# A change to a kernel

A Trainium2 kernel in raw Bass. Each change is traced through the code before it is run; then its result is given, and at the end why.

## The inputs

From the reference program:

~~~python
D_MODEL = 1024
BATCH = 1
SEQ = 512
DEPTH = 1
N_HEADS = 8
HEAD_DIM = D_MODEL // (2 * N_HEADS)
V_DIM = 2 * HEAD_DIM
ATT_QK_WIDTH = N_HEADS * 2 * HEAD_DIM
ATT_V_WIDTH = N_HEADS * V_DIM
ROPE_DIM = HEAD_DIM // 4
ROPE_THETA = 500000.0
Q_BLOCK = 128
POOL_WINDOWS = (2, 4, 8, 16)
N_POOL_GROUPS = 4
POOL_GROUP_IN = 128
POOL_WIDTH = N_POOL_GROUPS * POOL_GROUP_IN
POOL_GROUP_OUT = D_MODEL // N_POOL_GROUPS
N_BRANCHES = 2
D_FF = 4 * D_MODEL
IN_WIDTH = 2 * ATT_QK_WIDTH + ATT_V_WIDTH + POOL_WIDTH + N_BRANCHES * D_MODEL
RMS_EPS = 1e-6
SB_HEADS = 8
SB_HEAD_DIM = 64
SB_WIDTH = SB_HEADS * SB_HEAD_DIM
CONV_WIDTH = D_MODEL // 2
CONV_K = 3
MEM_LEN = 256
MEM_HEADS = 4
MEM_HEAD_DIM = D_MODEL // MEM_HEADS
FFN_HIDDEN = -(-8 * D_MODEL // (3 * 256)) * 256
EPS = 1e-6
IN_SPLITS = (SB_WIDTH, SB_WIDTH, SB_WIDTH, CONV_WIDTH, CONV_WIDTH, CONV_WIDTH, D_MODEL, D_MODEL)
IN_WIDTH_2 = sum(IN_SPLITS)
_drawn_inputs = setup_inputs
def setup_inputs(seed=0):
    out = dict(first_inputs(seed))
    for name, value in second_inputs(seed + 1).items():
        if name != "x":
            out[name + "_2"] = value
    return out
def setup_inputs(seed=0):
    import zlib
    import numpy as np
    out = dict(_drawn_inputs(seed))
    spreads = {}
    factors = {'lam_k1': 3.373,
     'lam_q2': 3.578,
     'subln_g': 5.017,
     'norm_mem_q_2': 8.0,
     'norm_mem_kv_2': 7.405,
     'norm_ffn_2': 8.0}
    for name, (base, spread) in spreads.items():
        noise = np.random.default_rng([zlib.crc32(name.encode()), seed]).standard_normal(out[name].shape)
        drawn = base * np.exp(spread * noise) if base else spread * noise
        out[name] = __import__('jax').numpy.asarray(drawn.astype(out[name].dtype))
    for name, factor in factors.items():
        out[name] = (out[name] * factor).astype(out[name].dtype)
    return out
~~~

## The kernel

This version passes the check below. Parts that the changes do not touch are left out, as marked.

~~~python
import math
from contextlib import ExitStack
import numpy as np
import concourse.bass as bass
from concourse import mybir
F32 = mybir.dt.float32
F32R = mybir.dt.float32r
I32 = mybir.dt.int32
ALU = mybir.AluOpType
ACT = mybir.ActivationFunctionType
AX = mybir.AxisListType.X
P = 128
S = 512
D = 1024
EPS = 1e-6
HEAD = 64
# ... lines 17 to 34 left out
ROT = slice(48, 80)
NRAW, NW = 3, 3
TABLES = {ACT.Exp: ("exp_and_others", "natural_log_exp_and_others"), ACT.Tanh: ("exp_and_others",),
          ACT.Ln: ("natural_log_exp_and_others",), ACT.Sigmoid: ("sigmoid_and_others",), ACT.Sin: ("trig_and_small",),
          ACT.Silu: ("silu_and_others",)}
ORDER_A = ("q0 k0 q1 k1 q2 k2 q3 k3 u0 a0 b0 q4 k4 q5 k5 w0 u1 a1 b1 q6 k6 q7 k7 w1 a2 b2 u2 a3 b3 a4 u3 w2 b4 a5 b5 "
# ... lines 41 to 59 stand in the diff
SLOTS, AHEAD = 10, 6
SUM_AT, ADDED, EARLY = (0, 1, 2, 5), 1, 7
PLACES = (0, 3, 1, 2, 0, 2, 0, 1)
HALF_S = S // 2
# ... lines 64 to 67 left out
FIRST = 288
PARTS = (slice(0, FIRST), slice(FIRST, S))
WIDTHS = (FIRST, S - FIRST)
ADDS = (("mlp", 7), *(("attn", k) for k in range(1, 8)))
ROWS = 2
def plan():
    u = [("va0", 0, 512), ("va", (0, 0), 512)]
    u += [("va", (h, kp), 1024) for h in range(2) for kp in range(4) if (h, kp) != (0, 0)]
    for kind, i in HEADS_A:
# ... lines 77 to 156 left out
        sums = ("sums", key, None, max(behind, self.plain_held[3]) if side == 0 else behind)
# ... lines 158 to 163 left out
class Order:
# ... lines 165 to 168 left out
        self.clock, self.jobs = 0, {}
# ... lines 170 to 191 left out
        while step not in self.emitted and not any(step in steps for steps in self.chains):
# ... lines 193 to 197 left out
        assert step in self.emitted, step
    def later(self, n, *step, first=False):
        at = self.jobs.setdefault(self.clock + n, [])
        at.insert(0 if first else len(at), step)
    def tick(self):
        self.clock += 1
        for step in self.jobs.pop(self.clock - 1, ()):
# ... lines 205 to 216 left out
        for q, (name, n, part, _) in enumerate(self.items):
# ... lines 218 to 328 left out
        for part in range(2):
# ... lines 330 to 379 left out
    def build(self):
# ... lines 381 to 401 left out
        for k in (6, 7):
            self.put("add", "attn", k - 1)
# ... lines 404 to 406 left out
        self.put("add", "attn", 7)
        self.put("acc_hi", "attn")
        self.put("acc_lo", "attn")
        self.v_gemm("va", 0, 4, {(3, 0): [("lam",)], (3, 2): [("norm", "attn")]}, ahead=(NW, NW, NW, NW - 1))
        between = {(0, 1): [("cols", "attn"), *(("vev", "va", 0, m) for m in range(4))]}
# ... lines 412 to 417 left out
        self.v_gemm("va", 1, 4, between, ahead=(NW - 1, NW, NW, NW))
        for n, tick in enumerate((0, 1, 3)):
            self.later(tick, "angles", n)
        self.later(5, "sines")
        for m in range(4):
            self.later(2 + m, "vev", "va", 1, m)
        self.heads_a()
        self.close_a()
        self.mlp()
        self.block_b()
        self.memory()
# ... lines 429 to 446 stand in the diff
    def rotate(self, p):
        if p > 0:
            self.later(1, "rot_in", p)
        if p == 0:
            for n, kind in ((2, "rot_raw"), (2, "rot_shuf"), (3, "rot_sin"), (3, "rot_add"), (4, "rot_hi"), (3, "rot_lo"),
                            (3, "rot_out"), (4, "rot_back")):
                self.later(n, kind, p)
        else:
            kinds = ("rot_raw", "rot_shuf", "rot_sin", "rot_add", "rot_hi", "rot_lo", "rot_out")
            for n, kind in enumerate(kinds):
                self.later(2 + n, kind, p)
    def heads_a(self):
        done, gated = {}, {}
        for n, (kind, i) in enumerate(HEADS_A):
            if n == FIRST_A:
                done = self.attention_a(self.clock + WAIT_A)
            if kind in ("q", "k"):
                w = int(kind == "k")
                self.gemm(kind, i, ("qk", i, w))
                self.later(0, "qk", i, w)
                if i == 1:
                    for j in ((0, 1), (2, 3))[w]:
                        self.later(1, "rot_first", j)
# ... lines 470 to 671 left out
        step = ("residual", "om", 0)
# ... lines 673 to 678 left out
        step = ("residual", "om", 1)
# ... lines 680 to 699 left out
        step = ("res_half", n, half)
# ... lines 701 to 771 left out
    def tally(self, *kinds, each=1, but=()):
        n, at = 0, {}
        for step in self.steps:
            if step[0] in kinds and step not in but:
                n += each
                at[step] = n
        return at
    def before(self, *kinds):
        prev, at = None, {}
        for step in self.steps:
# ... lines 782 to 785 left out
def program(nc, a, out):
    order = Order()
    steps, units, unit_of, turn_of, freed_by = order.steps, order.units, order.unit_of, order.turn_of, order.freed_by
    tally, before = order.tally, order.before
# ... lines 790 to 794 left out
    with ctx:
# ... lines 796 to 804 left out
        X = sb("X", [P, 8, S])
        T = sb("T", [P, 8, S])
# ... lines 807 to 811 left out
        QK = sb("QK", [P, 2, 8, S], F32R)
        QKh, QKl = QK[:, 0, :, :], QK[:, 1, :, :]
        WTh, WTl = sb("WTh", [P, 4, S], F32R), sb("WTl", [P, 4, S], F32R)
        ID = sb("ID", [P, P])
        ONE = sb("ONE", [P, P], F32R)
        MSK = sb("MSK", [P, S])
        GN = sb("GN", [P, N_GAIN])
        SM = sb("SM", [P, 28])
        CNT = sb("CNT", [P, N_CNT])
        G = pb("G", [P, 2, S])
        SC = pb("SC", [P, 2, S])
        TP = pb("TP", [P, 2, S])
        O = pb("O", [P, S])
        M = pb("M", [P, S])
# ... lines 826 to 831 left out
        NM = SM[:, 12:16]
# ... lines 833 to 845 left out
        SCm = SC[:, :, :].rearrange("p a (b m) -> p (a b) m", b=2)
        zbuf = [(MGh, MGl), (XGh, XGl)]
        fbuf = [(MGh, MGl), (XGh, XGl)]
        merged = [(QKh, QKl, k) for k in range(4)] + [(Vh, Vl, k) for k in range(4)]
# ... lines 850 to 853 left out
            return {6: COS, 7: X[:, 2, :]}.get(h, (X[:, 2, :], RB[:, :])[h % 2])
        def pooled(h):
            return X[:, 4 + h % 2, :]
        def head_of(h):
# ... lines 858 to 872 stand in the diff
                return WTh[:, s, :], WTl[:, s, :]
            at = slice(s % 2 * S, s % 2 * S + c)
            return WH[:, (s - 4) // 2, at], WL[:, (s - 4) // 2, at]
        def item_tile(q):
            name, n, part, c = items[q]
            if name == "f2" and n >= HALVED:
                at = slice((n - HALVED) * 768 + part * S, (n - HALVED) * 768 + part * S + c)
                return LASTh[:, at], LASTl[:, at]
            s = (q + 6) % SLOTS
            if s < 6:
                at = slice(s % 2 * S, s % 2 * S + c)
# ... lines 884 to 891 left out
        def blocks_before(p, g):
            return 4 * p + GROUPS[g][0]
        def turned_of(c):
            return ((WTh[:, :, :], WTl[:, :, :]), (QK[:, 0, 4:8, :], QK[:, 1, 4:8, :]))[c]
        def stacked(p):
            s, v = 2 * (p % 2), 4 + 2 * (p % 2)
            return ((Vh[:, v, :], Vl[:, v, :]), (QKh[:, s + 1, :], Vh[:, v + 1, :]), (QKl[:, s + 1, :], Vl[:, v + 1, :]))
# ... lines 899 to 920 left out
        SEVEN = ("t1", "t2", "b11", "t3", "b21", "b22", "t4")
# ... lines 922 to 934 left out
        d_gain, d_id, d_lam, d_f, d_pos, d_mask, d_cnt, d_mem, d_out = (sem(f"d_{n}") for n in (
# ... lines 936 to 950 left out
        sq_hi, sq_lo = sem("sq_hi"), sem("sq_lo")
# ... lines 952 to 957 left out
        for step in steps:
# ... lines 959 to 963 left out
        COL = tally("cols")
        lam_prod, lam_sum, lam_exp, lam_done = sem("lam_prod"), sem("lam_sum"), sem("lam_exp"), sem("lam_done")
        v_bank, v_hi, v_lo = sem("v_bank"), sem("v_hi"), sem("v_lo")
        VEV = tally("vev")
        VB, n = {}, 0
        for name, halves, banks in (("va", 2, 4), ("vb", 1, 4), ("vm", 2, 2)):
# ... lines 970 to 975 left out
        QKN = tally("qk")
# ... lines 977 to 980 left out
        PDH, PDL = tally("diff_hi"), tally("diff_lo")
        WIN_END, n = {}, 0
        for g, w in enumerate(POOL_W):
            n += 2 * (w.bit_length() - 1) + 3
            WIN_END[g] = n
        wp_first, y_done = sem("wp_first"), sem("y_done")
        WP = tally("wp")
        sa_done, sa_max, sa_exp = sem("sa_done"), sem("sa_max"), sem("sa_exp")
        SA = tally("scores_a")
        wa_inv, wa_second, wa_done = sem("wa_inv"), sem("wa_second"), sem("wa_done")
        WA = tally("weights_a")
        turned, wt_hi, wt_lo = sem("turned"), sem("wt_hi"), sem("wt_lo")
        TURN = tally("turn_a")
        pv_done = sem("pv_done")
        PV = tally("pv_a")
        o_sq, ss_done, ss_ln, rs_done, op_done, eps_set = (sem(n) for n in (
            "o_sq", "ss_done", "ss_ln", "rs_done", "op_done", "eps_set"))
        PVA, POST = tally("pv_a"), tally("ss_a")
        y_gated, mr_first, mr_done, mg_hi, mg_lo = (sem(n) for n in ("y_gated", "mr_first", "mr_done", "mg_hi", "mg_lo"))
        M_BEFORE = before("wp", "ss_a")
        MXO, MXY, MRG, MRH, MRL = (tally(n) for n in ("mix_o", "mix_y", "sum_a", "sum_hi", "sum_lo"))
        z_done, z_hi, z_lo = sem("z_done"), sem("z_hi"), sem("z_lo")
        UP, n = {}, 0
        for step in steps:
# ... lines 1005 to 1008 left out
        Z_ACT = tally("relu_a", "relu_b", "square_a", "square_b")
        fin_a = sem("fin_a")
        FINA = tally("final_a")
# ... lines 1012 to 1015 left out
        QKB = tally("qk_b")
# ... lines 1017 to 1055 left out
        def taken(name, n, part=1):
# ... lines 1057 to 1072 left out
        def outputs(n, half):
            w, base = WIDTHS[half], 8 * FIRST * half
# ... lines 1075 to 1081 left out
        def _(e):
            cst = a["cst"]
            for step in steps:
# ... lines 1085 to 1106 left out
                elif kind == "load" and arg[0] > 0:
                    _, v, third, behind = places.loads[arg[0]]
                    name, i, c = units[v]
                    if (name, i) == ("va", (0, 0)):
                        src = a["va"][0, 0][:, S:2 * S]
                    elif name in ("va", "vb", "vm"):
                        src = a[name][i[0], i[1]]
                    else:
                        src = a[name][i]
# ... lines 1116 to 1118 left out
                    e.dma_start(raw_tile(third)[:, 0:c], src).then_inc(LOADED[third], 16)
# ... lines 1120 to 1141 left out
                elif kind == "stack":
# ... lines 1143 to 1148 left out
                    if w == 0:
                        e.dma_start(q[0][c0].bitcast(F32), QKh[c0, s, :].bitcast(F32)).then_inc(d_qs, 16)
                        e.dma_start(q[0][c1].bitcast(F32), QKl[c0, s, :].bitcast(F32)).then_inc(d_qs, 16)
                        e.dma_start(q[1][c0].bitcast(F32), QKh[c1, s, :].bitcast(F32)).then_inc(d_qs, 16)
                        e.dma_start(q[1][c1].bitcast(F32), QKl[c1, s, :].bitcast(F32)).then_inc(d_qs, 16)
                    else:
                        e.dma_start(kh[1][c0].bitcast(F32), QKh[c1, s, :].bitcast(F32)).then_inc(d_ks, 16)
                        e.dma_start(kl[1][c0].bitcast(F32), QKl[c1, s, :].bitcast(F32)).then_inc(d_ks, 16)
                        e.dma_start(kh[1][c1].bitcast(F32), QKh[c1, s, :].bitcast(F32)).then_inc(d_ks, 16)
                        e.dma_start(kl[1][c1].bitcast(F32), QKl[c1, s, :].bitcast(F32)).then_inc(d_ks, 16)
                        e.wait_ge(d_ks, BEFORE[d_ks.name] + 64 * (p + 1))
                        e.dma_start(kh[0][c1].bitcast(F32), QKh[c0, s, :].bitcast(F32)).then_inc(d_ks0, 16)
                        e.dma_start(kl[0][c1].bitcast(F32), QKl[c0, s, :].bitcast(F32)).then_inc(d_ks0, 16)
                elif kind == "consts":
                    e.dma_start(ID[:, :], cst[:, K_ID:K_ID + P]).then_inc(d_id, 16)
# ... lines 1164 to 1166 left out
                    e.dma_start(MSK[:, :], cst[:, K_MA:K_MA + S]).then_inc(d_mask, 16)
# ... lines 1168 to 1192 left out
                elif kind == "rot_out":
                    p = arg[0]
                    e.wait_ge(r_hi, p + 1)
                    e.wait_ge(r_lo, p + 1)
                    for j in range(2 if p == 0 else 4):
# ... lines 1198 to 1204 stand in the diff
                elif kind == "mem_load":
                    e.wait_ge(tb_done, TB["turn_b", 3, 2])
                    e.dma_start(T[:, 0:4, :], a["mem"]).then_inc(d_mem, 16)
                elif kind == "out":
# ... lines 1209 to 1213 left out
        def _(e):
            def mm(dst, st, mv, start=False, stop=False):
                return e.matmul(dst, st, mv, start=start, stop=stop, skip_group_check=True)
# ... lines 1217 to 1259 left out
            def g_bank(g):
                if g < 2:
                    e.wait_ge(v_lo, VEV["vev", "va", 0, g])
# ... lines 1263 to 1266 left out
            def m_bank(step):
                last = M_BEFORE[step]
                if last is None:
                    e.wait_ge(v_lo, VEV["vev", "va", 0, 3])
# ... lines 1271 to 1274 left out
            def chunks(u, g, k0, k1):
                name, i, width = units[u]
                dst = SC[:, 0, :] if g == SPARE else G[:, g % 2, 0:MEM] if name == "km" else G[:, g % 2, :]
                if k0 == 0:
                    if g == SPARE:
                        e.wait_ge(sa_max, 2 * SA["scores_a", 7, 3] - 1)
# ... lines 1281 to 1327 left out
            for step in steps:
# ... lines 1329 to 1376 left out
                elif kind == "seventh":
# ... lines 1378 to 1382 left out
                    bank = (OM[n % 2], TP[:, 0, :], SC[:, n % 2, :], TP[:, 1, :], SC[:, n % 2, :], OM[n % 2], TP[:, 1, :])[j]
                    bank = bank[:, 0:HALF_S]
                    if j == 0:
# ... lines 1386 to 1389 left out
                        elif second:
                            e.wait_ge(ms_done, NRM["norm", "mlp" if mid else "ffn"])
                        else:
# ... lines 1393 to 1399 stand in the diff
                            e.wait_ge(seven_dve, SEVEN_DVE["w_less", pairs[n - 1]])
                    elif j == 2:
                        if first and mid:
                            e.wait_ge(g_empty, EMPTY["residual", "wo", 2])
                        elif second and mid:
                            e.wait_ge(sa_max, 2 * SA["scores_a", 7, 3])
# ... lines 1406 to 1409 left out
                    elif j == 3:
                        if first and mid:
                            e.wait_ge(wt_lo, TURN["turn_a", 7, 3])
# ... lines 1413 to 1421 left out
                    for kt in range(4):
                        at = slice(kt * P, (kt + 1) * P)
# ... lines 1424 to 1488 left out
                elif kind == "lam":
                    e.wait_ge(lam_prod, 1)
                    e.matmul(SC[:, 0, 0:2], ONEF[0:HEAD, :], LP, start=True, stop=True).then_inc(lam_sum, 1)
                elif kind == "norm":
# ... lines 1493 to 1495 left out
                    if ("acc_hi", arg[0]) in SQH:
                        e.wait_ge(sq_hi, SQH["acc_hi", arg[0]])
                        mm(norm_bank(arg[0]), ONE[:, :], SQh, start=True)
                        e.wait_ge(sq_lo, SQH["acc_hi", arg[0]])
# ... lines 1500 to 1509 left out
                elif kind == "cols":
                    if arg[0] == "attn":
                        e.wait_ge(r_done, NRM["norm", "attn"])
                        e.wait_ge(d_id, 16)
# ... lines 1514 to 1516 left out
                    for m in range(4):
                        t = mm(bank[:, m:m + 1], RB[:, m * P:(m + 1) * P], ID[:, 0:1], start=(m == 0), stop=(m == 3))
                    t.then_inc(col_sum, 1)
                elif kind == "wp":
                    i, j = arg
                    u = unit_of["wp", i]
                    c = slice(j * P, (j + 1) * P)
# ... lines 1524 to 1529 left out
                    if j == 0:
                        e.wait_ge(pd_lo, PDL["diff_lo", i])
                    mm(M[:, :], wh, MGl[:, 7, :])
                    if j == 0:
                        e.wait_ge(w_lo, u + 1)
                    mm(M[:, :], wl, MGh[:, 7, :], stop=True).then_inc(wp_first if j == 0 else unit_done, 1)
                elif kind == "scores_a":
                    h, i = arg
# ... lines 1538 to 1569 stand in the diff
                    if h in (0, 4):
                        e.wait_ge(v_lo, VEV["vev", "va", h // 4, 3])
                    if h > 0:
                        e.wait_ge(op_done, h)
                    e.wait_ge(wt_lo, TURN["turn_a", h, 3])
                    pv_heads(O, (WTh, WTl), lambda j: 2 * j + h // 4, h % 4).then_inc(pv_done, 1)
                elif kind == "ss_a":
                    h = arg[0]
                    m_bank(step)
                    e.wait_ge(oq_hi, OQH["sq_a", h])
                    mm(M[:, :], ONE[:, :], MGh[:, h, :], start=True)
                    e.wait_ge(oq_lo, OQH["sq_a", h])
                    mm(M[:, :], ONE[:, :], MGl[:, h, :], stop=True).then_inc(ss_done, 1)
                elif kind == "scores_b":
# ... lines 1584 to 1589 left out
                    for i in GROUPS[g]:
                        qs, n = slice(i * P, (i + 1) * P), (i + 1) * P
                        for c in range(2):
                            if (p, i) == (0, 0):
                                e.wait_ge(v_lo, VEV["vev", "vb", 0, c])
# ... lines 1595 to 1600 left out
                elif kind == "turn_b":
                    p, g = arg
                    n_before = blocks_before(p, g)
                    e.wait_ge(wb_done, n_before + len(GROUPS[g]))
                    for c in range(2):
                        if n_before == 0:
                            e.wait_ge(v_lo, VEV["vev", "vb", 0, 2 + c])
# ... lines 1608 to 1617 left out
                elif kind == "pv_b":
                    p = arg[0]
                    for c, bank in enumerate((O, M)):
                        if p > 0:
                            e.wait_ge(ob_lo, 2 * p - 1 + c)
                        elif c == 0:
                            e.wait_ge(v_lo, VEV["vev", "vb", 0, 3])
# ... lines 1625 to 1629 left out
                elif kind == "scores_m":
                    h = arg[0]
                    for m in range(4):
# ... lines 1633 to 1638 left out
                        for kk in range(2):
                            c = 2 * h + kk
                            qs = slice(m * P, (m + 1) * P)
# ... lines 1642 to 1652 left out
                elif kind == "turn_m":
                    h = arg[0]
                    e.wait_ge(sm_done2, 4 * (h + 1))
                    for mb in range(2):
                        if h == 0:
                            e.wait_ge(v_lo, VEV["vev", "vm", 0, mb])
# ... lines 1659 to 1663 left out
                elif kind == "pv_m":
                    h = arg[0]
                    for dd in range(2):
# ... lines 1667 to 1672 left out
                        elif h == 2:
                            e.wait_ge(v_lo, VEV["vev", "vm", 1, dd])
                        else:
                            e.wait_ge(om_lo, 2 * (h - 1) + dd + 1)
                        for mb in range(2):
# ... lines 1678 to 1680 left out
                            e.wait_ge(v_lo, VEV["vev", "vm", col // S, mb])
# ... lines 1682 to 1687 left out
        def _(e):
# ... lines 1689 to 1695 left out
            def root(ms, r, n):
# ... lines 1697 to 1700 left out
                e.activation(r, r, ACT.Exp, scale=-0.5).then_inc(r_exp, 1)
            x_of = {"mlp": "wo", "mq": "mx", "ffn": "om", "fin": "f2"}
            for step in steps:
                kind, arg = step[0], step[1:]
                if kind == "load" and arg[0] == 0:
                    e.dma_start(RAW[:, 0, 0:S], a["va"][0, 0][:, 0:S]).then_inc(d_raw[0], 16)
# ... lines 1707 to 1714 left out
                elif kind == "split_hi":
# ... lines 1716 to 1720 left out
                    else:
                        e.wait_ge(pv_done, PV["pv_a", 7])
                    if j in (0, 1, 3, 6):
                        e.wait_ge(t_sum, SUMMED["tile_sum", f, (0, 1, 3, 6).index(j)])
# ... lines 1725 to 1755 left out
                elif kind == "sq":
                    name, k = arg
                    acc, sqs = STAT[name]
                    src = TMv[:, k, :] if name == "mem" else X[:, k, :]
# ... lines 1760 to 1784 left out
                    e.activation(acc if k == 0 else sqs[k % len(sqs)], src, ACT.Square).then_inc(sq_done, 1)
# ... lines 1786 to 1798 left out
                elif kind == "lam":
                    table(ACT.Exp)
                    e.wait_ge(lam_sum, 1)
                    e.activation(LE, SC[:, 0, 0:2], ACT.Exp).then_inc(lam_exp, 1)
                elif kind == "vev":
# ... lines 1804 to 1809 left out
                    if name != "vm" and m == 0:
                        e.wait_ge(col_done, COL["cols", "attn" if name == "va" else "mix"])
                    if name == "vb" and m == 0:
                        e.wait_ge(unit_done, unit("dn", 31))
                    src = {("va", 0): (G[:, 0, :], G[:, 1, :], O[:, :], M[:, :]),
                           ("va", 1): (SC[:, 0, :], SC[:, 1, :], TP[:, 0, :], TP[:, 1, :]),
                           ("vb", 0): (SC[:, 0, :], SC[:, 1, :], TP[:, 0, :], TP[:, 1, :]),
                           ("vm", 0): (TP[:, 0, :], TP[:, 1, :]), ("vm", 1): (O[:, :], M[:, :])}[name, half][m]
                    v = {"va": 2 * m + half, "vb": m, "vm": 4 + 2 * m + half}[name]
                    hi(Vh[:, v, :], src, 1.0 if name == "vm" else RC[:, m:m + 1]).then_inc(v_hi, 1)
# ... lines 1820 to 1824 left out
                elif kind == "sines":
                    table(ACT.Sin)
                    e.wait_ge(rot_step, 13)
                    e.wait_ge(xn_lo, 2)
                    e.activation(COS, A2, ACT.Sin).then_inc(sin_done, 1)
                    e.activation(SIN, A0, ACT.Sin, scale=SGN).then_inc(sin_done, 1)
                elif kind == "qk":
# ... lines 1832 to 1838 stand in the diff
                    e.wait_ge(r_sum, p + 1)
                    hi(RTh, T[:, 0, :]).then_inc(r_hi, 1)
                elif kind == "gate":
                    h, w = arg
# ... lines 1843 to 1853 left out
                    e.activation(gate_of(h, w), G[:, turn_of[step] % 2, :], ACT.Tanh, scale=0.5).then_inc(g_moved, 1)
# ... lines 1855 to 1870 left out
                elif kind == "wp_out":
# ... lines 1872 to 1877 left out
                        e.wait_ge(mr_done, MRG["sum_a", 2 * g - 2 + j])
                    elif j == 0:
                        e.wait_ge(half_gain, 2)
                        e.wait_ge(xn_lo, 8)
# ... lines 1882 to 1903 stand in the diff
                    e.wait_ge(pv_done, PV["pv_a", h])
                    if h >= 2:
                        e.wait_ge(mr_first, MXO["mix_o", h - 2])
                    else:
                        e.wait_ge(xn_lo, 8)
                    e.activation(head_of(h), O[:, :], ACT.Square).then_inc(o_sq, 1)
                    if h == 0:
                        e.wait_ge(unit_done, unit("va", (1, 3)))
                    e.wait_ge(o_sq, PVA["pv_a", h])
# ... lines 1913 to 1916 left out
                elif kind == "rs_a":
                    rs = head_of(arg[0])
                    table(ACT.Ln)
                    e.wait_ge(oq_lo, OQH["sq_a", arg[0]])
                    if arg[0] == 0:
                        e.wait_ge(eps_set, 1)
                    e.wait_ge(ss_done, POST["ss_a", arg[0]])
                    e.activation(rs, M[:, :], ACT.Ln, bias=EPSC).then_inc(ss_ln, 1)
                    e.wait_ge(ss_ln, POST["ss_a", arg[0]])
                    e.activation(rs, rs, ACT.Exp, scale=-0.5).then_inc(rs_done, 1)
                elif kind == "sum_hi":
                    h = arg[0]
                    e.wait_ge(mr_done, MRG["sum_a", h])
                    if h == 0:
                        e.wait_ge(unit_done, unit("va", (1, 3)))
# ... lines 1932 to 1962 left out
                elif kind == "qk_b":
# ... lines 1964 to 1967 left out
                    hi(QKh[:, 2 * (p % 2) + w, :], G[:, turn_of[step] % 2, :], HEAD ** -0.5 if w == 0 else 1.0).then_inc(
# ... lines 1969 to 1987 left out
                elif kind == "fail_b":
# ... lines 1989 to 1997 left out
                    e.activation(T[:, 4:6, at], SC[:, :, at], ACT.Sigmoid, scale=-1.0).then_inc(sb_fail, 1)
                    if t >= 2:
                        e.wait_ge(tb_done, 2 * t - 2)
                    e.activation(weight_pair(t, at), SC[:, :, at], ACT.Sigmoid).then_inc(sb_win, 1)
# ... lines 2002 to 2073 left out
                elif kind == "item_hi":
# ... lines 2075 to 2084 left out
                    if name == "st":
                        b, k = b_tiles(n), TURN7[n] // 2 + 1
                        src = b[SEVEN[part]]
# ... lines 2088 to 2105 left out
                    else:
                        third = next(x[2] for x in fetches if x[:2] == (name, n))
                        src = raw_tile(third)[:, part * S:part * S + c]
# ... lines 2109 to 2216 left out
        def _(e):
# ... lines 2218 to 2231 left out
            for step in steps:
# ... lines 2233 to 2303 left out
                elif kind == "acc_lo":
                    e.wait_ge(sq_hi, SQH["acc_hi", arg[0]])
                    lo(SQl, STAT[arg[0]][0], SQh).then_inc(sq_lo, 1)
                elif kind == "norm":
# ... lines 2308 to 2310 left out
                    if arg[0] == "mlp":
                        e.wait_ge(turned, TURN["turn_a", 7, 3])
                    e.wait_ge(sum_done, SUM[step])
                    e.tensor_scalar(ms, norm_bank(arg[0])[:, 0:n], 1.0 / D, EPS, ALU.mult, ALU.add).then_inc(ms_done, 1)
# ... lines 2315 to 2320 left out
                elif kind == "mean":
                    hs = PARTS[arg[0]]
                    e.wait_ge(ln_done, NRM["norm_half", arg[0]])
                    e.tensor_scalar(T[:, 6, hs], M[:, hs], P / D, P * EPS, ALU.mult, ALU.add).then_inc(ms_done, 1)
# ... lines 2325 to 2328 left out
                elif kind == "norm2":
                    e.wait_ge(w_hi, unit("su", (15, 6)))
                    e.wait_ge(sum_done, SUM[step] - 1)
                    e.tensor_scalar(T[:, 6, :], M[:, :], EPS / D, EPS * EPS, ALU.mult, ALU.add).then_inc(n2_step, 1)
                    e.wait_ge(sum_done, SUM[step])
                    e.wait_ge(n2_step, 1)
                    e.scalar_tensor_tensor(T[:, 4, :], O[:, :], 1.0 / D, T[:, 6, :], ALU.mult, ALU.add).then_inc(ms_done, 1)
# ... lines 2336 to 2343 left out
                elif kind == "lam_prod":
                    e.wait_ge(d_lam, 16)
                    e.tensor_tensor(LP, SM[0:HEAD, 8:12:2], SM[0:HEAD, 9:12:2], ALU.mult).then_inc(lam_prod, 1)
# ... lines 2347 to 2350 left out
                elif kind == "vev":
                    name, half, m = arg
                    src = {("va", 0): (G[:, 0, :], G[:, 1, :], O[:, :], M[:, :]),
# ... lines 2354 to 2357 left out
                    e.wait_ge(v_hi, VEV[step])
                    lo(Vl[:, v, :], src, Vh[:, v, :], None if name == "vm" else RC[:, m:m + 1]).then_inc(v_lo, 1)
                elif kind == "angles" and arg[0] == 0:
# ... lines 2361 to 2368 left out
                    e.tensor_scalar(A1, A1, MAGIC, None, ALU.add).then_inc(rot_step, 1)
                    e.wait_ge(rot_step, 4)
                    e.tensor_scalar(A1, A1, MAGIC, None, ALU.subtract).then_inc(rot_step, 1)
                elif kind == "angles" and arg[0] == 1:
                    for j, c in enumerate((C1, C2, C3)):
                        e.wait_ge(rot_step, 5 + j)
                        e.scalar_tensor_tensor(A0, A1, -c, A0, ALU.mult, ALU.add).then_inc(rot_step, 1)
                elif kind == "angles":
# ... lines 2377 to 2379 left out
                    e.tensor_tensor(A2, A2, A0, ALU.add).then_inc(rot_step, 1)
                    e.wait_ge(rot_step, 10)
                    e.tensor_scalar(A2, A2, math.pi / 2, None, ALU.add).then_inc(rot_step, 1)
# ... lines 2383 to 2385 left out
                elif kind == "qk":
# ... lines 2387 to 2389 left out
                    lo(QKl[:, slot(h, w), :], g, QKh[:, slot(h, w), :], HEAD ** -0.5 if w == 0 else None).then_inc(
                        g_empty, 1)
                elif kind == "rot_raw":
                    p = arg[0]
                    e.wait_ge(d_rin, 64 * (p + 1))
                    e.tensor_tensor(T[:, 0, :], T[:, 0, :], T[:, 1, :], ALU.add).then_inc(r_raw, 1)
# ... lines 2396 to 2407 left out
                elif kind == "rot_add":
# ... lines 2409 to 2411 left out
                    e.tensor_tensor(T[:, 0, :], T[:, 0, :], T[:, 2, :], ALU.add).then_inc(r_sum, 1)
# ... lines 2413 to 2416 left out
                elif kind == "win":
                    g, j = arg
                    w, src, dst = 2 ** j, (0, 1, 2, 1)[j], (1, 2, 1, 2)[j]
# ... lines 2420 to 2424 left out
                    e.tensor_copy(F[:, dst, 0:w], F[:, src, 0:w]).then_inc(win_step, 1)
                    e.tensor_tensor(F[:, dst, w:S], F[:, src, w:S], F[:, src, 0:S - w], ALU.add).then_inc(win_step, 1)
                    n_win += 2
                elif kind == "diff":
                    g = arg[0]
                    w = POOL_W[g]
                    src = {2: 1, 4: 2, 8: 1, 16: 2}[w]
                    u, s_, d_ = F[:, 0, :], F[:, src, :], F[:, 3 - src, :]
# ... lines 2433 to 2441 left out
                elif kind == "diff_lo":
                    d_ = F[:, (2, 1, 2, 1)[arg[0]], :]
                    e.wait_ge(pd_hi, PDH["diff_hi", arg[0]])
# ... lines 2445 to 2469 stand in the diff
                        e.wait_ge(lam_done, 1)
                    e.wait_ge(wa_inv, s + 1)
                    e.tensor_scalar(p_, p_, RL[:, j + 1:j + 2], NLAM, ALU.mult, ALU.mult).then_inc(wa_second, 1)
                    e.wait_ge(wa_second, s + 1)
                    e.scalar_tensor_tensor(w_, w_, RL[:, j:j + 1], p_, ALU.mult, ALU.add).then_inc(wa_done, 1)
# ... lines 2475 to 2481 stand in the diff
                elif kind == "op_a":
                    h = arg[0]
                    rs = head_of(h)
                    e.wait_ge(rs_done, POST["ss_a", h])
                    if h == 0:
                        e.wait_ge(half_gain, 1)
                    e.scalar_tensor_tensor(rs, O[:, :], gain(G_SUB, 0), rs, ALU.mult, ALU.mult).then_inc(op_done, 1)
                elif kind == "mix_o":
# ... lines 2490 to 2492 left out
                    e.wait_ge(op_done, POST["ss_a", h])
                    e.scalar_tensor_tensor(m, m, 1.0, head_of(h), ALU.add, ALU.mult).then_inc(mr_first, 1)
                elif kind == "mix_y":
# ... lines 2496 to 2499 left out
                    e.scalar_tensor_tensor(pooled(h), y, 1.0, pooled(h), ALU.add, ALU.mult).then_inc(y_gated, 1)
                elif kind == "sum_a":
# ... lines 2502 to 2505 left out
                    e.tensor_tensor(m, m, pooled(h), ALU.add).then_inc(mr_done, 1)
# ... lines 2507 to 2510 left out
                elif kind == "residual":
# ... lines 2512 to 2522 left out
                    e.tensor_tensor(X[:, n, :], X[:, n, :], bank, ALU.add).then_inc(g_empty, 1)
# ... lines 2524 to 2551 left out
                elif kind == "qk_b":
# ... lines 2553 to 2555 left out
                    lo(QKl[:, s, :], G[:, turn_of[step] % 2, :], QKh[:, s, :], HEAD ** -0.5 if w == 0 else None).then_inc(
# ... lines 2557 to 2562 left out
                elif kind == "taps":
# ... lines 2564 to 2566 left out
                    e.scalar_tensor_tensor(c[:, 1:S], v[:, 0:S - 1], conv_tap(p, 1), c[:, 1:S], ALU.mult,
                                           ALU.add).then_inc(c_taps, 1)
                    e.wait_ge(c_taps, 2 * p + 1)
                    e.scalar_tensor_tensor(c[:, 2:S], v[:, 0:S - 2], conv_tap(p, 0), c[:, 2:S], ALU.mult,
                                           ALU.add).then_inc(c_taps, 1)
# ... lines 2572 to 2580 left out
                elif kind == "scores_b":
# ... lines 2582 to 2592 left out
                    e.tensor_tensor(dg, dg, mask, ALU.add).then_inc(sb_masked, 1)
# ... lines 2594 to 2607 left out
                elif kind == "wt_b":
                    p, g = arg
                    for c in range(2):
                        h_, l_ = turned_of(c)
                        for i in GROUPS[g]:
                            v = TP[:, c, columns_of(i)].rearrange("p (j q) -> p j q", q=P)
                            at = slice(i * P, (i + 1) * P)
                            e.wait_ge(wtb_hi, 2 * blocks_before(p, g) + (c + 1) * len(GROUPS[g]))
# ... lines 2616 to 2712 left out
                elif kind == "item_lo":
                    q = arg[0]
                    name, n, part, c = items[q]
                    if name == "st":
                        src = b_tiles(n)[SEVEN[part]]
                    else:
                        third = next(x[2] for x in fetches if x[:2] == (name, n))
                        src = raw_tile(third)[:, part * S:part * S + c]
# ... lines 2721 to 2945 left out
~~~

## The check

Each version is built for the chip and then run in the instruction-level simulator with its race detector on. The run must end, and the outputs must be finite and agree with the reference within bounds. A version can fail by a data race, a semaphore race, a deadlock, NaN or inf, wrong values, a read of memory that it has not written, or a refusal by the build. The simulator fills memory that was never written with NaN and refuses most reads of bytes that still belong to an earlier tile.

## Change 1, to the kernel above

~~~diff
--- before.py
+++ after.py
@@ -41,19 +41,22 @@
            "a6 w3 b6 a7 b7")
 NAMES_A = {"q": "q", "k": "k", "a": "g0", "b": "g1", "u": "pool", "w": "wp"}
 HEADS_A = [(NAMES_A[word[0]], int(word[1])) for word in ORDER_A.split()]
-FIRST_A, WAIT_A, PACE_A, BACKLOG = 6, 2, 7 / 3, 6
+FIRST_A, WAIT_A, PACE_A, BACKLOG = 6, 2, 7, 6
 SPARE = -1
 FREED_BY = {2: 0, 3: 1, 4: 2, 5: 3, 7: 4}
 GROUPS = ((0, 1), (2,), (3,))
-STAGES_A = (("exp_a", 1), ("weights_a", 2), ("turn_a", 4), ("wt_a", 5))
+RUNS_A = ((0, (2, 1)), (3, (3, 0)))
+TURNS_A = ((4, (2,)), (7, (1, 0)), (9, (3,)))
+TURNS_LAST = ((4, (2,)), (7, (1, 0, 3)))
+PLACE_A = (2, 1, 3, 0)
 STAGES_B = (("fail_b", 1), ("weights_b", 2), ("turn_b", 4), ("wt_b", 5))
 CLOSING_B = (("pv_b", 6), ("out_b", 7))
 PACE_B = 3
 ORDER_B = "q0 k0 u0 q1 k1 c0 g0 u1 c1 q2 k2 g1 q3 k3 u2 c2 g2 u3 c3 g3"
 NAMES_B = {"q": "qb", "k": "kb", "u": "ub", "c": "gc", "g": "gb"}
 PAIRS_B = [(NAMES_B[word[0]], int(word[1])) for word in ORDER_B.split()]
-CLOSING_A = (("pv_a", 6), ("sq_a", 7), ("sq_lo", 8), ("ss_a", 9), ("rs_a", 10), ("op_a", 11))
-CLOSING_LAST = (("pv_a", 6), ("sq_a", 7), ("sq_lo", 7), ("ss_a", 8), ("rs_a", 9), ("op_a", 10))
+CLOSING_A = (("pv_a", 11), ("sq_a", 12), ("sq_lo", 13), ("ss_a", 14), ("rs_a", 15), ("op_a", 16))
+CLOSING_LAST = (("pv_a", 9), ("sq_a", 10), ("sq_lo", 10), ("ss_a", 11), ("rs_a", 12), ("op_a", 13))
 WARM = 10
 HALVED = 4
 DIRECT = 6
@@ -429,18 +432,22 @@
         self.ffn()
     def attention_a(self, start):
         done = {}
-        for t in range(24):
-            h, group = t // 3, GROUPS[t % 3]
-            o = start + int(t * PACE_A) - self.clock
-            for i in group:
-                self.later(o, "scores_a", h, i)
-                for kind, n in STAGES_A:
-                    self.later(o + n, kind, h, i)
-            if i == 3:
-                closing = CLOSING_A if h < 7 else CLOSING_LAST
-                for kind, n in closing:
-                    self.later(o + n - ((kind, h) == ("sq_lo", 6)), kind, h)
-                done[h] = self.clock + o + closing[-1][1]
+        for h in range(8):
+            o = start + h * PACE_A - self.clock
+            for at, run in RUNS_A:
+                for i in run:
+                    self.later(o + at, "scores_a", h, i)
+                for kind, n in (("exp_a", 1), ("weights_a", 2)):
+                    for i in run:
+                        self.later(o + at + n, kind, h, i)
+            for at, turn in TURNS_A if h < 7 else TURNS_LAST:
+                for n, kind in enumerate(("turn_a", "wt_a")):
+                    for i in turn:
+                        self.later(o + at + n, kind, h, i)
+            closing = CLOSING_A if h < 7 else CLOSING_LAST
+            for kind, n in closing:
+                self.later(o + n - ((kind, h) == ("sq_lo", 6)), kind, h)
+            done[h] = self.clock + o + closing[-1][1]
         return done
     def merge_a(self, h, at):
         self.chain(at - self.clock, ("mix_o", h), ("sum_a", h), ("sum_hi", h), ("sum_lo", h))
@@ -858,15 +865,20 @@
             return X[:, 6 + h % 2, :]
         def slot(h, w):
             return 2 * (h % 4) + w
-        def group_of(s):
-            return 3 * (s // 4) + (0, 0, 1, 2)[s % 4]
-        def last_of(t):
-            return 4 * (t // 3) + (1, 2, 3)[t % 3]
         def columns_of(i):
             return slice(2 * P, 3 * P) if i == 0 else slice(0, (i + 1) * P)
-        def weight_of(s, c):
-            t = group_of(s)
-            return T[:, (3 + t % 3, 6 + t % 2)[c], columns_of(s % 4)]
+        WEIGHTS = T[:, 3:8, :].rearrange("p a s -> p (a s)")
+        def nth_score(h, i):
+            return 4 * h + PLACE_A.index(i)
+        def weight_of(i, c):
+            run, n = int(i in (3, 0)), (i + 1) * P
+            base = (2 * run + c) * 5 * P + (0 if i in (2, 3) else (3 * P, 4 * P)[run])
+            return WEIGHTS[:, base:base + n]
+        def scores_of(i, c):
+            n = (i + 1) * P
+            return SC[:, c, 0:n] if i >= 2 else TP[:, 1, c * n:(c + 1) * n]
+        def turn_bank(h, i):
+            return 1 if (h, i) == (7, 3) else 0
         def w_tile(v):
             s, c = places.slot[v], units[v][2]
             if s < 4:
@@ -1198,7 +1210,7 @@
                         sl = slot(2 * p + j // 2, j % 2)
                         e.dma_start(QK[ROT, :, sl, :].bitcast(F32), T[32 * j:32 * j + 32, 1:3, :]).then_inc(d_rout, 16)
                 elif kind == "mask_b":
-                    e.wait_ge(sa_max, 2 * SA["scores_a", 7, 3])
+                    e.wait_ge(sa_max, 2 * SA["scores_a", 7, 0])
                     e.wait_ge(prep_dve, PREP_DVE["a_lo", 0, 3])
                     for c in range(2):
                         e.dma_start(MSK[:, c * P:(c + 1) * P], cst[:, K_MB:K_MB + P]).then_inc(d_mask, 16)
@@ -1393,7 +1405,7 @@
                             e.wait_ge(seven_dve, SEVEN_DVE["c12", pairs[n - 2]])
                     elif j == 1:
                         if first and mid:
-                            e.wait_ge(wt_lo, TURN["turn_a", 7, 2])
+                            e.wait_ge(wt_lo, TURN["turn_a", 7, 0])
                         elif first:
                             e.wait_ge(tm_lo, 8)
                         else:
@@ -1538,32 +1550,45 @@
                     n = (i + 1) * P
                     sq_, sk_ = slot(h, 0), slot(h, 1)
                     qs = slice(i * P, (i + 1) * P)
-                    if i == 0:
+                    if i == 2:
                         e.wait_ge(d_rout, 64 * (h // 2 + 1))
                         e.wait_ge(g_empty, EMPTY["qk", h, 1])
                     for part in range(3):
                         for c in range(2):
                             r = slice(c * HEAD, (c + 1) * HEAD)
                             q, k = ((QKh, QKh), (QKh, QKl), (QKl, QKh))[part]
-                            if part == 0 and (h, i) == (0, 0):
+                            if part == 0 and (h, i) == (0, 2):
                                 e.wait_ge(v_lo, VEV["vev", "va", 1, c])
-                            elif part == 0 and i != 1:
-                                e.wait_ge(sa_max, 2 * SA[step] - 3 + c)
-                            t = mm(SC[:, c, columns_of(i)], q[r, sq_, qs], k[r, sk_, 0:n], start=(part == 0), stop=(part == 2))
+                            elif part == 0 and i == 2:
+                                e.wait_ge(sa_max, 2 * SA["scores_a", h - 1, 3] - 1 + c)
+                            elif part == 0 and i == 3:
+                                e.wait_ge(sa_max, 2 * SA["scores_a", h, 2] - 1 + c)
+                            elif part == 0 and c == 0 and (h, i) == (0, 1):
+                                e.wait_ge(v_lo, VEV["vev", "va", 1, 3])
+                            elif part == 0 and c == 0 and i == 1:
+                                e.wait_ge(sa_max, 2 * SA["scores_a", h - 1, 0])
+                            elif part == 0 and c == 0:
+                                e.wait_ge(sa_max, 2 * SA["scores_a", h, 1])
+                            t = mm(scores_of(i, c), q[r, sq_, qs], k[r, sk_, 0:n], start=(part == 0), stop=(part == 2))
                             if part == 2:
                                 t.then_inc(sa_done, 1)
                 elif kind == "turn_a":
                     h, i = arg
-                    src = weight_of(4 * h + i, 0)
-                    if h == 0 and i < 2:
-                        e.wait_ge(v_lo, VEV["vev", "va", 1, 2 + i])
-                    else:
-                        e.wait_ge(wt_lo, TURN[step] - 2)
+                    src, at = weight_of(i, 0), columns_of(i).start
+                    if (h, i) == (0, 2):
+                        e.wait_ge(v_lo, VEV["vev", "va", 1, 2])
+                        e.wait_ge(d_id, 16)
+                    elif i == 2:
+                        e.wait_ge(wt_lo, TURN["turn_a", h - 1, 3])
+                    elif i == 1:
+                        e.wait_ge(wt_lo, TURN["turn_a", h, 2])
+                    elif (h, i) == (7, 3):
+                        e.wait_ge(sa_max, 2 * SA["scores_a", 7, 0])
+                    elif i == 3:
+                        e.wait_ge(wt_lo, TURN["turn_a", h, 0])
                     e.wait_ge(wa_done, WA["weights_a", h, i])
-                    if (h, i) == (0, 0):
-                        e.wait_ge(d_id, 16)
                     for j in range(i + 1):
-                        t = e.transpose(TP[:, i % 2, j * P:(j + 1) * P], src[:, j * P:(j + 1) * P], ID[:, :])
+                        t = e.transpose(TP[:, turn_bank(h, i), at + j * P:at + (j + 1) * P], src[:, j * P:(j + 1) * P], ID[:, :])
                     t.then_inc(turned, 1)
                 elif kind == "pv_a":
                     h = arg[0]
@@ -1832,7 +1857,7 @@
                     h, w = arg
                     e.wait_ge(unit_done, gemm_done(step))
                     if h >= 4:
-                        e.wait_ge(sa_done, 2 * SA["scores_a", h - 4, 3])
+                        e.wait_ge(sa_done, 2 * SA["scores_a", h - 4, 0])
                     hi(QKh[:, slot(h, w), :], G[:, turn_of[step] % 2, :], HEAD ** -0.5 if w == 0 else 1.0).then_inc(qk_hi, 1)
                 elif kind == "rot_hi":
                     p = arg[0]
@@ -1882,22 +1907,22 @@
                     hi(pooled(j), M[:, :], gain(G_PS, 2 * g + j)).then_inc(y_done, 1)
                 elif kind == "exp_a":
                     h, i = arg
-                    s = 4 * h + i
+                    s = nth_score(h, i)
                     table(ACT.Exp)
                     if s >= 2:
                         e.wait_ge(wa_inv, s - 1)
                     for c in range(2):
                         j = 2 * (s % 2) + c
                         e.wait_ge(sa_max, 2 * s + c + 1)
-                        e.activation(weight_of(s, c), weight_of(s, c), ACT.Exp, bias=NM[:, j:j + 1], scale=-1.0,
+                        e.activation(weight_of(i, c), weight_of(i, c), ACT.Exp, bias=NM[:, j:j + 1], scale=-1.0,
                                      accum_out=LS[:, j:j + 1]).then_inc(sa_exp, 1)
                 elif kind == "wt_a":
                     h, i = arg
                     n = i + 1
-                    if i == 0 and h > 0:
+                    if i == 2 and h > 0:
                         e.wait_ge(pv_done, PV["pv_a", h] - 1)
                     e.wait_ge(turned, TURN["turn_a", h, i])
-                    v = TP[:, i % 2, 0:n * P].rearrange("p (j q) -> p j q", q=P)
+                    v = TP[:, turn_bank(h, i), columns_of(i)].rearrange("p (j q) -> p j q", q=P)
                     hi(WTh[:, 0:n, i * P:(i + 1) * P], v).then_inc(wt_hi, 1)
                 elif kind == "sq_a":
                     h = arg[0]
@@ -2445,25 +2470,24 @@
                     lo(MGl[:, 7, :], d_, MGh[:, 7, :]).then_inc(pd_lo, 1)
                 elif kind == "scores_a":
                     h, i = arg
-                    s, n = 4 * h + i, (i + 1) * P
+                    s, n = nth_score(h, i), (i + 1) * P
                     if s == 0:
                         e.wait_ge(d_mask, 16)
                     if s >= 2:
                         e.wait_ge(sa_exp, 2 * (s - 1))
-                    g = group_of(s)
                     for c in range(2):
                         j = 2 * (s % 2) + c
-                        if c == 0 and g >= 3:
-                            e.wait_ge(turned, last_of(g - 3) + 1)
-                        if c == 1 and g >= 2:
-                            e.wait_ge(wa_done, last_of(g - 2) + 1)
-                        e.wait_ge(sa_done, 2 * last_of(g) + c + 1)
-                        e.tensor_tensor_reduce(weight_of(s, c), SC[:, c, columns_of(i)], MSK[:, S - n:S], -1.0, 3.0e38, ALU.add,
+                        if h > 0 and c == 0:
+                            e.wait_ge(turned, TURN["turn_a", h - 1, i])
+                        elif h > 0:
+                            e.wait_ge(wa_done, WA["weights_a", h - 1, i])
+                        e.wait_ge(sa_done, 2 * s + c + 1)
+                        e.tensor_tensor_reduce(weight_of(i, c), scores_of(i, c), MSK[:, S - n:S], -1.0, 3.0e38, ALU.add,
                                                ALU.min, NM[:, j:j + 1]).then_inc(sa_max, 1)
                 elif kind == "weights_a":
                     h, i = arg
-                    s = 4 * h + i
-                    w_, p_, j = weight_of(s, 0), weight_of(s, 1), 2 * (s % 2)
+                    s = nth_score(h, i)
+                    w_, p_, j = weight_of(i, 0), weight_of(i, 1), 2 * (s % 2)
                     e.wait_ge(sa_exp, 2 * (s + 1))
                     e.reciprocal(RL[:, j:j + 2], LS[:, j:j + 2]).then_inc(wa_inv, 1)
                     if s == 0:
@@ -2475,7 +2499,7 @@
                 elif kind == "wt_a":
                     h, i = arg
                     n = i + 1
-                    v = TP[:, i % 2, 0:n * P].rearrange("p (j q) -> p j q", q=P)
+                    v = TP[:, turn_bank(h, i), columns_of(i)].rearrange("p (j q) -> p j q", q=P)
                     c = slice(i * P, (i + 1) * P)
                     e.wait_ge(wt_hi, TURN["turn_a", h, i])
                     lo(WTl[:, 0:n, c], v, WTh[:, 0:n, c]).then_inc(wt_lo, 1)
~~~

### Trace

1. The hunks, in order.
 - Constants: `PACE_A` goes from 7/3 to 7. `RUNS_A`, `TURNS_A`, `TURNS_LAST` and `PLACE_A` are new, and the closing offsets grow.
 - `attention_a`: one head per 7 ticks, with scores in runs (2,1) and (3,0).
 - Helpers: `weight_of` uses tiles 3..7 of `T` as flat columns. `scores_of` puts blocks 0 and 1 in `TP[:, 1]`. `turn_bank` uses TP bank 0, except block (7,3).
 - `mask_b` and `seventh`: the names of the last step change.
 - PE `scores_a` and `turn_a`: new waits on `sa_max`, `v_lo` and `wt_lo`.
 - ACT `qk`, `exp_a`, `wt_a`: new indices.
 - DVE `scores_a`, `weights_a`, `wt_a`: new indices, and the waits through `last_of` go away.

2. Order of steps. Head 0 with start s gives scores 2,1 at s, exp at s+1, weights at s+2, scores 3,0 at s+3, turn 2 at s+4, turns 1,0 at s+7 and turn 3 at s+9. Head 1 starts at s+7. Its jobs are filed after head 0's, so turns 1,0 of head 0 come before its scores. Head 0's `pv_a` at s+11 comes before head 1's turn 2 at s+11. `nth_score(h, i)` gives 4h + 0,1,2,3 for i = 2,1,3,0, the order of emission, so it agrees with `tally("scores_a")`. The last block is (7,0) with s = 31, and `mask_b` waits for 2·32 = 64. The numbering holds.

3. Do the weight regions overlap? `WEIGHTS` has 5·512 = 2560 columns. For run 0, c=0, block 2 takes 0..384 and block 1 takes 384..640. With c=1 these begin at 640. For run 1, c=0, block 3 takes 1280..1792 and block 0 takes 1792..1920; c=1 ends at 2560. All are disjoint and inside T tiles 3..7. Reuse by the next head waits for `turned` of the same block (c=0) and `wa_done` of the same block (c=1). That closes the reuse of SBUF.

4. Statistics columns: j = 2(s%2)+c. DVE waits `sa_exp >= 2(s-1)` before writing `NM`, and ACT waits `wa_inv >= s-1` before writing `LS`. For s=2 this is sa_exp 2 and wa_inv 1, the finish of s=0. Closed.

5. Can the waits form a cycle? Scores (h,1) wait for `sa_max` of (h-1,0), scores (h,0) for (h,1), and scores (h,3) for (h,2), all earlier DVE steps. Turn (h,3) waits for `wt_lo` of (h,0), emitted at +8 against +9. Turn (7,3) goes to bank 1 after `sa_max` of (7,0), at an earlier tick. In the printed schedule each is produced earlier, so no deadlock appears.

6. Scores of block 1 of head 0, in `TP[:, 1]`, with n = 256. The destinations are `TP[:, 1, c * n:(c + 1) * n]`: 0..256 for c=0 and 256..512 for c=1, both in one 2 KiB bank. The loop is `for part in range(3)` outside `for c in range(2)`, with `start=(part == 0)`. Trips are:
 - part 0, c=0: start, clears the bank's bits and writes the hh product at 0..256;
 - part 0, c=1: start, clears the whole bank's bits again and writes 256..512;
 - part 1, c=0: no start, and the bits at 0..256 are clear.
 The Trainium skill's PSUM page says `first_mm` clears the whole bank over the quadrants written, and a matmul without it overwrites where the bit is clear. So part 1 replaces the hh product for c=0, and part 2 only adds to part 1. The c=0 scores of blocks 1 and 0 keep just the two small cross products in every head. The values are finite and wrong. In the old code c chose separate SC banks.

7. Is DVE ordered against PE in that bank? PE runs `if part == 2: t.then_inc(sa_done, 1)` for each c. For block 1 of head 0, s=1: c=0 lifts `sa_done` to 3, and PE goes straight on to part 2, c=1, which writes 256..512 of the same bank. DVE runs `e.wait_ge(sa_done, 2 * s + c + 1)`, which is 3 for c=0, and then reads `TP[:, 1, 0:256]`. Nothing makes that read wait for the matmul of c=1, whose increment is 4. The Trainium skill's PSUM page says a TensorE write and a VectorE read of one bank and quadrant collide even at disjoint columns. The wait on `sa_exp` applies only from s=2, and even there it says nothing of the new matmul. The deleted wait `2 * last_of(g) + c + 1` made DVE read block 0 only after block 1's matmul in the same SC bank was done; the new one has no such cover. This is an unordered bank conflict, present for each block 1 and 0.

8. The same question for `turn_a`. Blocks 1 and 0 both go to TP bank 0, at columns 0..256 and 256..384. In the i=0 case no `wt_lo` branch is taken (only i=2, i=1 and i=3 have one); it waits only for `wa_done` of (h,0). Turn (h,1) increments `turned`, and ACT's `wt_a` (h,1) waits just for `TURN["turn_a", h, 1]` before reading 0..256. PE may then be writing turn (h,0) in that bank. No line orders the two. The former `i % 2` put those two in separate banks. A second unordered conflict stands.

9. Row tiles: c=0 takes rows 0..63 and c=1 rows 64..127 of the operands, and both now write one bank back to back. The Trainium skill warns that different row tiles must not reach one bank at the same time. Program order of PE alone separates them, so this adds to the trouble of step 7.

10. Remaining places, briefly. `qk` for h >= 4 waits for `sa_done` of (h-4,0), now the last block of the head. `wt_a` for i=2 of head h waits for `pv_done` of h-1 before overwriting `WTh`, and i=2 is the first block turned. The first writes to TP bank 1 wait for `vev` 3, to bank 0 for `vev` 2, and to the SC banks for `vev` 0 and 1. `seventh` j=1 uses `TP[:, 0]` after `wt_lo` of (7,0), and j=3 uses `TP[:, 1]` after that of (7,3). These are ordered.

11. Weighing. The written-bits fault of step 6 gives wrong finite scores on every schedule, but would be seen only when outputs are compared. The bank conflicts of steps 7 and 8 have no ordering on any schedule, and the first arises at block 1 of head 0, during the run and under the race detector. The forecast is a stop on a PSUM bank conflict between the PE write of c=1 and the DVE read of c=0 in `TP[:, 1]`, with wrong values behind it if the detector lets that pass.

Verdict before the run: it fails with a data race (chance of passing: 5 in 100).

### Result

The version failed with a data race.

~~~text
PsumBankConflict: PSUM bank conflict (core 0): PE WRITE(TP) and the earlier PE WRITE(TP) both use PSUM bank 5, partitions 0-31, and nothing orders them: the earlier instruction is PE instruction #384 and engine PE is only synchronized with PE instructions through #329. PSUM collision: two Tensor Engine matmuls from different row tiles (stationary operands at SBUF partitions 0 and 64, tiling mode 64x128) write the same PSUM bank quadrant (partitions 0-127 and 0-127) without ordering. The PE array runs different row tiles of one tiling mode concurrently; on trn2 this is NRT error 1004 (PSUM_COLLISION) at 4 or more fp32 columns per matmul and silently wrong sums at 1-2 columns.
Prior Instruction I-1618 :  PE Matmult wait:S[v_lo]>=8 out=[dt.float32@TP_set+512:[[1024, 128], [1, 256]]] in=[dt.float32r@QK_set+512:[[8192, 64], [1, 256]], dt.float32r@QK_set+128:[[8192, 64], [1, 128]]] start_tensor_calc=True stop_tensor_calc=False tile_size=(64, 128) tile_position=(0, 0) 
Current Instruction I-1619 :  PE Matmult out=[dt.float32@TP_set+768:[[1024, 128], [1, 256]]] in=[dt.float32r@QK_set+524800:[[8192, 64], [1, 256]], dt.float32r@QK_set+524416:[[8192, 64], [1, 128]]] start_tensor_calc=True stop_tensor_calc=False tile_size=(64, 128) tile_position=(64, 0) 
~~~

## Trying a fix

The message pairs two PE writes of PSUM bank 5: I-1618 (`TP_set+512`, row tile 0) and I-1619 (`TP_set+768`, row tile 64), parts 0 of block (0,1). `scores_of` set this off: `TP[:, 1]` holds both c. Queue order does not separate row tiles, so step 9's row-tile concern applies; steps 6 to 8 name further faults. For blocks 1 and 0, c=0 must finish all parts before c=1 starts, and DVE must await both. This keeps the new bank plan. In `turn_a`, ACT may read block 1 while PE writes block 0, and ACT may read block 0 beside DVE's `lo` of block 1. Making PE wait there would deadlock: DVE's next-head `scores_a` precedes that `lo`. The readers must wait instead.

~~~diff
--- before.py
+++ after.py
@@ -1554,6 +1554,7 @@
                         e.wait_ge(d_rout, 64 * (h // 2 + 1))
                         e.wait_ge(g_empty, EMPTY["qk", h, 1])
-                    for part in range(3):
-                        for c in range(2):
+                    for outer in range(2 if i < 2 else 3):
+                        for inner in range(3 if i < 2 else 2):
+                            part, c = (inner, outer) if i < 2 else (outer, inner)
                             r = slice(c * HEAD, (c + 1) * HEAD)
                             q, k = ((QKh, QKh), (QKh, QKl), (QKl, QKh))[part]
@@ -1570,4 +1571,6 @@
                             elif part == 0 and c == 0:
                                 e.wait_ge(sa_max, 2 * SA["scores_a", h, 1])
+                            elif part == 0:
+                                e.wait_ge(sa_done, 2 * SA[step] - 1)
                             t = mm(scores_of(i, c), q[r, sq_, qs], k[r, sk_, 0:n], start=(part == 0), stop=(part == 2))
                             if part == 2:
@@ -1922,5 +1925,7 @@
                     if i == 2 and h > 0:
                         e.wait_ge(pv_done, PV["pv_a", h] - 1)
-                    e.wait_ge(turned, TURN["turn_a", h, i])
+                    e.wait_ge(turned, TURN["turn_a", h, 0 if i == 1 else i])
+                    if i == 0:
+                        e.wait_ge(wt_lo, TURN["turn_a", h, 1])
                     v = TP[:, turn_bank(h, i), columns_of(i)].rearrange("p (j q) -> p j q", q=P)
                     hi(WTh[:, 0:n, i * P:(i + 1) * P], v).then_inc(wt_hi, 1)
@@ -2482,5 +2487,5 @@
                         elif h > 0:
                             e.wait_ge(wa_done, WA["weights_a", h - 1, i])
-                        e.wait_ge(sa_done, 2 * s + c + 1)
+                        e.wait_ge(sa_done, 2 * s + (2 if i < 2 else c + 1))
                         e.tensor_tensor_reduce(weight_of(i, c), scores_of(i, c), MSK[:, S - n:S], -1.0, 3.0e38, ALU.add,
                                                ALU.min, NM[:, j:j + 1]).then_inc(sa_max, 1)
~~~

PE's wait for 2s+1 on `sa_done` orders the row tiles, and c=1's `start` now comes after c=0's sum is complete. DVE's wait for 2s+2 keeps its reads behind both writes. ACT reads block 1 after both transposes, and block 0 after DVE's `lo` of block 1. Every awaited increment comes from an earlier step or from PE's matmuls of the same step, so these waits add no cycle. The remaining risk is a further conflict or ordering fault in left-out lines; a pass is likely. Chance of passing: 82 in 100.

The patched version passed the check.

The pass confirms that completion waits order the row tiles; it tests no hunk alone, and the patched version was not run on a chip. The patch cures the fault and keeps the bank plan and the runs. It gives up, for blocks 1 and 0, the overlap of c=0 with c=1 and of ACT's block 0 `hi` with DVE's block 1 `lo`. That last order could instead stand in DVE's wait on `wt_hi`.

## Why change 1 failed

The deciding rule stands in the message and in the Trainium skill's PSUM page: different row tiles of one tiling mode run concurrently and must not write one bank quadrant at once. In the kernel before the change `SC[:, c, columns_of(i)]` gave each c its own bank. A chip would meet this fault too: at 256 columns the page gives error 1004.

The trace in hindsight. The class was right but by a wrong cause: step 11 named the PE write against the DVE read. Step 9 held the true pair, but its "Program order of PE alone separates them" led it to count the pair only as an addition to step 7. The pair is a fault by itself, since queue order does not keep row tiles apart. Step 11's forecast of a stop at the DVE read is false: the run stopped earlier, between two PE writes. Step 6 (cleared bits), step 7 (DVE read) and step 8 (turn bank) follow from the code but were not shown by a run of their own. The patched version has none of them: c=0 finishes before c=1 starts, DVE waits for both, and ACT's `wt_a` of block 1 waits for block 0 on `turned`. It also makes ACT's `wt_a` of block 0 wait on `wt_lo`, for a pair of reads in one bank that the trace did not name.

To carry over. When a change packs two matmul outputs into one PSUM bank and the same 32-partition quadrants, compare the stationary operands' start partitions: if they are different row tiles of one tiling mode, look for a completion wait or an explicit drain between them, since PE program order is not enough.
